# A change to a kernel

A Trainium2 kernel in raw Bass. Each change is traced through the code before it is run; then its result is given, and at the end why.

## The inputs

From the reference program:

~~~python
D_MODEL = 1024
BATCH = 1
SEQ = 512
DEPTH = 2
GRID_W = 64
CTX_LEN = 256
MLA_HEADS = 8
MLA_NOPE = 64
MLA_ROPE = 32
MLA_QK = MLA_NOPE + MLA_ROPE
MLA_V = 64
MLA_Q_RANK = 768
MLA_KV_RANK = 256
MLA_WIDTH = MLA_HEADS * MLA_V
MLA_SCALE = 1.0 / math.sqrt(MLA_QK)
NA_HEADS = 4
NA_HEAD_DIM = 64
NA_WIDTH = NA_HEADS * NA_HEAD_DIM
NA_WIN_R = 8
NA_WIN_C = 16
NA_SCALE = 1.0 / math.sqrt(NA_HEAD_DIM)
POOL_WINDOWS = (2, 4, 8, 16)
POOL_GROUPS = 4
POOL_GROUP_DIM = 64
POOL_WIDTH = POOL_GROUPS * POOL_GROUP_DIM
MIX_WIDTH = MLA_WIDTH + NA_WIDTH + POOL_WIDTH
IN_COLS = MLA_Q_RANK + MLA_KV_RANK + MLA_ROPE + 3 * NA_WIDTH + POOL_WIDTH
D_FF = 2816
N_MOD = 9
ROPE_BASE = 10000.0
Q_BLOCK = 128
EPS = 1e-6
kernel_name = "hybrid_mla_natten_pool_macaron_dit"
_drawn_inputs = setup_inputs
def setup_inputs(seed: int = 0) -> dict:
    key = jax.random.key(seed)
    ks = jax.random.split(key, 24)
    f32 = jnp.float32
    L = DEPTH
    def nrm(k, shape, s):
        return jax.random.normal(k, shape, f32) * s
    return {
        "x": nrm(ks[0], (BATCH, SEQ, D_MODEL), 1.0),
        "c": nrm(ks[1], (BATCH, D_MODEL), 1.0),
        "ctx": nrm(ks[2], (BATCH, CTX_LEN, D_MODEL), 1.0),
        "c_ctx": nrm(ks[3], (D_MODEL,), 1.0),
        "w_mod": nrm(ks[4], (L, D_MODEL, N_MOD * D_MODEL), 0.5 * D_MODEL ** -0.5),
        "b_mod": nrm(ks[5], (L, N_MOD * D_MODEL), 0.02),
        "w_ffn_gate": nrm(ks[6], (L, 2, D_MODEL, D_FF), D_MODEL ** -0.5),
        "w_ffn_up": nrm(ks[7], (L, 2, D_MODEL, D_FF), D_MODEL ** -0.5),
        "w_ffn_down": nrm(ks[8], (L, 2, D_FF, D_MODEL), D_FF ** -0.5),
        "w_in": nrm(ks[9], (L, D_MODEL, IN_COLS), D_MODEL ** -0.5),
        "g_cq": 1.0 + nrm(ks[10], (L, MLA_Q_RANK), 0.05),
        "w_q_up": nrm(ks[11], (L, MLA_Q_RANK, MLA_HEADS * MLA_QK), MLA_Q_RANK ** -0.5),
        "g_ckv": 1.0 + nrm(ks[12], (L, MLA_KV_RANK), 0.05),
        "w_kv_up": nrm(ks[13], (L, MLA_KV_RANK, MLA_HEADS * (MLA_NOPE + MLA_V)), MLA_KV_RANK ** -0.5),
        "g_mla_q": 1.0 + nrm(ks[14], (L, MLA_QK), 0.05),
        "g_mla_k": 1.0 + nrm(ks[15], (L, MLA_QK), 0.05),
        "g_na_q": 1.0 + nrm(ks[16], (L, NA_HEAD_DIM), 0.05),
        "g_na_k": 1.0 + nrm(ks[17], (L, NA_HEAD_DIM), 0.05),
        "na_rpb": nrm(ks[18], (L, NA_HEADS, 2 * NA_WIN_R - 1, 2 * NA_WIN_C - 1), 0.1),
        "w_pool": nrm(ks[19], (L, POOL_GROUPS, POOL_GROUP_DIM, POOL_GROUP_DIM), POOL_GROUP_DIM ** -0.5),
        "pool_scale": 1.0 + nrm(ks[20], (L, POOL_WIDTH), 0.05),
        "w_out": nrm(ks[21], (L, MIX_WIDTH, D_MODEL), MIX_WIDTH ** -0.5),
    }
def setup_inputs(seed=0):
    import zlib
    import numpy as np
    out = dict(_drawn_inputs(seed))
    spreads = {}
    factors = {'ctx': 3.042,
     'g_cq': 8.0,
     'g_ckv': 8.0,
     'g_mla_q': 8.0,
     'g_mla_k': 8.0,
     'g_na_q': 8.0,
     'g_na_k': 8.0,
     'na_rpb': 25.055,
     'pool_scale': 5.949}
    for name, (base, spread) in spreads.items():
        noise = np.random.default_rng([zlib.crc32(name.encode()), seed]).standard_normal(out[name].shape)
        drawn = base * np.exp(spread * noise) if base else spread * noise
        out[name] = __import__('jax').numpy.asarray(drawn.astype(out[name].dtype))
    for name, factor in factors.items():
        out[name] = (out[name] * factor).astype(out[name].dtype)
    return out
~~~

## The kernel

This version passes the check below. Parts that the changes do not touch are left out, as marked.

~~~python
from contextlib import ExitStack
import numpy as np
import concourse.bass as bass
from concourse import mybir
F32 = mybir.dt.float32
F32R = mybir.dt.float32r
ALU = mybir.AluOpType
ACT = mybir.ActivationFunctionType
AX_X = mybir.AxisListType.X
P = 128
D_MODEL = 1024
KD = D_MODEL // P
SEQ, CTX = 512, 256
TOK = SEQ + CTX
PARTS = ((0, SEQ), (SEQ, TOK))
DEPTH = 2
GRID_W = 64
MLA_HEADS, NOPE, ROPE, V_DIM = 8, 64, 32, 64
QK = NOPE + ROPE
Q_RANK, KV_RANK = 768, 256
MLA_SCALE = QK ** -0.5
NA_HEADS, NA_DIM, WIN_R, WIN_C = 4, 64, 8, 16
# ... lines 23 to 34 left out
RPB_R, RPB_C = 2 * WIN_R - 1, 2 * WIN_C - 1
BIAS_SLOTS = RPB_R - 1
STATS = 6
V_BMOD, V_GCQ, V_GCKV, V_PSC, V_GQ, V_GK, V_GNQ, V_GNK, V_C = 0, 72, 78, 80, 82, 83, 84, 85, 86
# ... lines 39 to 59 left out
UNITS = [units_of(l) for l in range(DEPTH)]
# ... lines 61 to 65 left out
PIECES = [("qn", KD, 2560, NA_WIDTH, c * P, P) for c in range(2)] + [("kn", KD, 0, NA_WIDTH, c * P, P) for c in range(2)] + \
# ... lines 67 to 69 left out
T_P = len(MIX_ORDER)
T_WO = T_P + len(PIECES)
PIECE_OF = {"qn": (0, 2, 2560, NA_WIDTH, NA_WIDTH, KD), "kn": (2, 4, 0, NA_WIDTH, NA_WIDTH, KD),
# ... lines 73 to 106 left out
    def half(self, plus=0, times=1):
# ... lines 108 to 134 left out
def program(nc, x, c, ctx_in, c_ctx, w_mod, b_mod, w_gate, w_up, w_down, w_in, g_cq, w_q_up, g_ckv, w_kv_up,
            g_mla_q, g_mla_k, g_na_q, g_na_k, na_rpb, w_pool, pool_scale, w_out,
            k_ident, k_cos, k_sin, k_invcnt, out, na_bias):
    with ExitStack() as ctx:
        def sem(name):
            return ctx.enter_context(nc.semaphore(name))
        base = (nc.sbuf_base + 63) // 64 * 64
        place = {}
        def sb(name, shape, dt, at=None, off=0):
            nonlocal base
            size = int(np.prod(shape[1:])) * 4
            if at is None:
                start, base = base, base + (size + 31) // 32 * 32
            else:
                start = place[at][0] + off
                assert off + size <= place[at][1] + 0, (name, off, size, place[at])
            place[name] = (start, size)
            return nc.alloc_sbuf_tensor_at(name, shape, dt, offset=start)
        xT = sb("xT", [P, KD, TOK], F32)
        sb("wring", [P, 2 * HALF * P + 2 * WREG], F32)
# ... lines 155 to 168 left out
        sb("sarea", [P, 2 * HALF * TOK], F32)
        s_hi = sb("s_hi", [P, HALF, TOK], F32R, "sarea", 0)
        s_lo = sb("s_lo", [P, HALF, TOK], F32R, "sarea", HALF * TOK * 4)
        sb("scratch", [P, 4 * TOK], F32)
# ... lines 173 to 183 left out
        turned = sb("turned", [P, 2, MLA_HEADS // 2 * ROPE], F32, "harea", (KD * TOK + 3 * HALF_Q) * 4)
        k_st = sb("k_st", [P, 3, MLA_HEADS * QK], F32, "wring", hi_at + 2304 * 4)
        RQ, RK = Q_RANK // P, KV_RANK // P
        cq_hi = sb("cq_hi", [P, RQ, TOK], F32R, "sarea", 0)
        cq_lo = sb("cq_lo", [P, RQ, TOK], F32R, "sarea", RQ * TOK * 4)
        ck_at = 2 * RQ * TOK * 4
        ck_hi = sb("ck_hi", [P, RK, TOK], F32R, "sarea", ck_at)
        ck_lo = sb("ck_lo", [P, RK, TOK], F32R, "sarea", ck_at + RK * TOK * 4)
# ... lines 192 to 199 stand in the diff
        wo_first = sb("wo_first", [P, 2, KD * P], F32, "sarea", 8 * TOK * 4)
        pu = sb("pu", [P, POOLW], F32, "sarea", na_at)
        pool_lo = sb("pool_lo", [P, TOK], F32R, "sarea", na_at)
        ps = [sb(f"ps{i}", [P, POOLW], F32, "sarea", na_at + (i + 1) * POOLW * 4) for i in range(2)]
        inv_cnt = sb("inv_cnt", [P, POOLW], F32, "sarea", na_at + 3 * POOLW * 4)
        pool_hi = sb("pool_hi", [P, TOK], F32R, "sarea", na_at + 4 * POOLW * 4)
        pt_hi, pt_lo = (sb(n, [P, TOK // P, 4, P], F32R, "wring", 4 * i * TOK * 4) for i, n in enumerate(("pt_hi", "pt_lo")))
        prob = sb("prob", [P, 3, TOK], F32, "wring", 8 * TOK * 4)
        att_set = [[sb(n, [P, TOK], F32R, at, off * TOK * 4) for n, at, off in places]
                   for places in ((("qs_hi0", "sarea", 8), ("qs_lo0", "sarea", 9), ("ks_hi0", "sarea", 10),
# ... lines 210 to 216 stand in the diff
        nstat = sb("nstat", [P, 2, TOK // P], F32)
        cos_t = sb("cos_t", [P, SEQ // P, ROPE], F32)
        sin_t = sb("sin_t", [P, SEQ // P, ROPE], F32)
        gain_r = sb("gain_r", [P, DEPTH, 2, ROPE], F32)
        turn = sb("turn", [P, 2, 2, SEQ // P, ROPE], F32, "mod_raw", 2 * TOK * 4)
        kr_t = sb("kr_t", [P, TOK // P, ROPE], F32, "mod_acc", 0)
        kr_n = sb("kr_n", [P, TOK // P, ROPE], F32, "mod_acc", TOK // P * ROPE * 4)
        kr_tmp = sb("kr_tmp", [P, SEQ // P, ROPE], F32, "mod_acc", 2 * (TOK // P) * ROPE * 4)
        u_stat = sb("u_stat", [P, 2, 4, MLA_HEADS], F32)
        c_stat = sb("c_stat", [P, 7, 8], F32)
        stat = sb("stat", [P, STATS, 3], F32)
        ident = sb("ident", [P, P], F32)
# ... lines 229 to 238 left out
        pair = [ctx.enter_context(nc.psum_tensor(f"pair{i}", [P, 1024], F32)) for i in range(2)]
        pmid = ctx.enter_context(nc.psum_tensor("pmid", [P, 1024], F32))
        psum2 = ctx.enter_context(nc.psum_tensor("psum2", [P, 1024], F32))
        mod_row_ps = [x[0:2, a:a + MOD_GROUP * P] for x in (pmid, psum2) for a in (0, 512)]
        x_loaded, const_loaded = sem("x_loaded"), sem("const_loaded")
# ... lines 244 to 250 left out
        mod_loaded, mod_step, mod_summed, mod_pair_read = (
            sem(f"mod_{k}") for k in ("loaded", "step", "summed", "pair_read"))
        mod_first_loaded = [sem(f"mod_first_loaded{i}") for i in range(START_MOD // MOD_GROUP)]
        mod_done, mod_row_act, mod_row_dve = sem("mod_done"), sem("mod_row_act"), sem("mod_row_dve")
        mod_turned, mod_started = sem("mod_turned"), sem("mod_started")
        mv_ready = sem("mv_ready")
        gate_ready = sem("gate_ready")
        n_sq, n_acc, n_sum, n_std, n_rstd = (sem(f"n_{k}") for k in ("sq", "acc", "sum", "std", "rstd"))
        n_bc, n_t, n_hi, n_lo = (sem(f"n_{k}") for k in ("bc", "t", "hi", "lo"))
        s_hi_done = sem("s_hi_done")
        bias_neg, bias_filled, bias_stored = sem("bias_neg"), sem("bias_filled"), sem("bias_stored")
        table_loaded, turn_ready = sem("table_loaded"), sem("turn_ready")
        inv_loaded = sem("inv_loaded")
        pads_set, pool_step, pool_hi_done, pool_lo_done = (
            sem(n) for n in ("pads_set", "pool_step", "pool_hi_done", "pool_lo_done"))
        c_sq, c_added, c_hi, c_sum, c_read, c_root = (sem(f"c_{k}") for k in ("sq", "added", "hi", "sum", "read", "root"))
        u_sq, u_sum, u_std, u_rec, u_t = (sem(f"u_{k}") for k in ("sq", "sum", "std", "rec", "t"))
        k_summed, k_refined = sem("k_summed"), sem("k_refined")
        kr_out, kr_sq, kr_sum, kr_turn = (sem(f"kr_{k}") for k in ("out", "sq", "sum", "turn"))
        q_part, q_turned, k_staged = sem("q_part"), sem("q_turned"), sem("k_staged")
# ... lines 271 to 278 stand in the diff
        s_lo_done = sem("s_lo_done")
        out_staged, out_stored = sem("out_staged"), [sem("out_stored0"), sem("out_stored1")]
        def load(eng, t, src, dst):
            if not (t.stride == 0 and t.const < 2):
                eng.wait_ge(w_lo_done, t.n(-1))
            eng.dma_start(dst, src).then_inc(w_loaded[t.odd], 16)
        def split_hi(eng, t, w, done, raw=w_raw):
# ... lines 286 to 290 left out
            eng.activation(w_hi[:, t.odd, 0:w], raw[:, t.odd, 0:w], ACT.Copy).then_inc(w_hi_done, 1)
        def split_lo(eng, t, w, raw=w_raw):
# ... lines 293 to 295 left out
            eng.tensor_tensor(w_lo[:, t.odd, 0:w], raw[:, t.odd, 0:w], w_hi[:, t.odd, 0:w].bitcast(F32),
                              ALU.subtract).then_inc(w_lo_done, 1)
# ... lines 298 to 301 left out
        def products(eng, outs, chunks, rhs, cols, before_chunk=None):
# ... lines 303 to 306 left out
            for k in range(chunks):
                if before_chunk:
                    before_chunk(k)
                first, end = k == 0, k == chunks - 1
# ... lines 311 to 321 left out
        def wtile(t, per=P):
# ... lines 323 to 357 left out
        def norm_std(eng, q):
# ... lines 359 to 363 left out
            eng.activation(nstat[:, 0, 0:m], n["psum"][:, 0:m], ACT.Sqrt, bias=eps[:, 0:1],
                           scale=1.0 / (n["chunks"] * P)).then_inc(n_std, 1)
# ... lines 366 to 429 left out
        for l in range(DEPTH):
            for b in range(3):
# ... lines 432 to 434 left out
                add_norm(chunks=KD, w=w, src=lambda k, w=w: x_chunk(k, w), psum=psum2, mods=mv_count,
                         scale=lambda k, p: mv[:, 0, k, p:p + 1], shift=lambda k, p: mv[:, 1, k, p:p + 1],
# ... lines 437 to 673 left out
        def mo(l, kind, c=0):
# ... lines 675 to 714 left out
        def unit_product(eng, l, u):
            kind, g, t = UNITS[l][u]
            o = uo(l, u)
            _, p_end, off, pitch, n, chunks = PIECE_OF[unit_key(UNITS[l][u])]
# ... lines 719 to 721 left out
            for k in range(chunks):
                ah, al = hi[:, k, t * P:(t + 1) * P], lo[:, k, t * P:(t + 1) * P]
                for c in range(0, n, 512):
                    m = min(512, n - c)
                    at, dst = off + k * pitch + c, pair[o.odd][:, c:c + m]
# ... lines 727 to 800 left out
        def y_cols(l):
            return q_cols(l)
        def mix_tile_load(eng, l, n):
            t = Nth(0, 1, MIX_T0[l] + n)
            if n >= T_P:
                kind, chunks, _, _, c0, m = PIECES[n - T_P]
# ... lines 807 to 831 left out
        def wo_load(eng, l, t, raw=w_raw):
# ... lines 833 to 835 left out
        def mix_sp(eng, l):
# ... lines 837 to 844 left out
            nb = att_chunks(l)
            eng.wait_ge(ev_act, EV_ACT[l + 1])
            eng.wait_ge(ev_dve, EV_DVE[l + 1])
            eng.wait_ge(bias_stored, 16 * bias_dmas)
# ... lines 849 to 860 stand in the diff
        def piece_views(l, p):
            _, chunks, off, pitch, c0, m = PIECES[p]
            t = Nth(0, 1, MIX_T0[l] + T_P + p)
            hi, lo = (x[:, off:off + chunks * pitch].rearrange("p (k m) -> p k m", k=chunks)[:, :, c0:c0 + m]
                      for x in (reg_hi, reg_lo))
            return t, w_raw[:, t.odd, 0:chunks * m].rearrange("p (k m) -> p k m", k=chunks), hi, lo
        def piece_hi(eng, l, p):
            t, raw, hi, _ = piece_views(l, p)
# ... lines 869 to 872 left out
            eng.activation(hi, raw, ACT.Copy).then_inc(w_hi_done, 1)
        def piece_lo(eng, l, p):
            t, raw, hi, lo = piece_views(l, p)
            eng.wait_ge(w_hi_done, t.n(1))
            eng.tensor_tensor(lo, raw, hi.bitcast(F32), ALU.subtract).then_inc(w_lo_done, 1)
# ... lines 878 to 886 left out
        def unit_heads(kind, o):
            if kind == "kv":
                return pair[o.odd][:, :].rearrange("p (h d) -> p h d", d=NOPE + V_DIM)[:, :, 0:NOPE]
            d = QK if kind == "q" else NA_DIM
# ... lines 891 to 898 stand in the diff
            t0 = MIX_T0[l]
            x_norm_act(eng, X_NORM[l, 1])
            for n, (kind, c) in enumerate(MIX_ORDER):
                t, outs = Nth(0, 1, t0 + n), mix_outs(l, n)
                if MIX_ORDER[n + 1:] and MIX_ORDER[n + 1][0] == "wpool":
                    eng.wait_ge(pool_step, pool_steps(l, MIX_ORDER[n + 1][1] + 1))
                    for a, b, at in pool_parts(l):
                        eng.activation(pool_hi[:, a:b], ps[0][:, at:at + b - a], ACT.Copy)\
                           .then_inc(pool_hi_done, 2 // len(pool_parts(l)))
                if kind in ("cq", "ckv"):
                    o = outs[0]
                    i, added, w, acc_x, hi, _, gain = latent(l, kind, c)
                    eng.wait_ge(acc_done, o.n(1))
                    if c == 0:
                        eng.activation(acc_x[:, 0:w], pair[o.odd][:, 0:w], ACT.Square).then_inc(c_sq, 1)
                    else:
                        if added >= 2:
                            eng.wait_ge(c_added, added - 1)
                        eng.activation(sq[:, added % 2, 0:w], pair[o.odd][:, 0:w], ACT.Square).then_inc(c_sq, 1)
# ... lines 918 to 924 left out
            for s in range(len(units) + 2):
                if s < len(units):
                    (kind, g, t), o, nu = units[s], uo(l, s), NORMED[l][s]
                    eng.wait_ge(acc_done, o.n(1))
                    if kind == "vn":
                        eng.activation(kr_t[:, t, :], pair[o.odd][:, NA_WIDTH:VN_PITCH], ACT.Copy).then_inc(kr_out, 1)
# ... lines 931 to 933 left out
                    else:
                        if s == 0:
                            eng.wait_ge(c_added, 6 * (l + 1))
                        if nu >= 2:
                            eng.wait_ge(u_sum, nu - 1)
# ... lines 939 to 945 stand in the diff
                    dst, gain = (q_f, V_GQ) if kind == "q" else (k_f, V_GK)
                    for b in range(TURNS[kind]):
                        h = 4 * (g + b)
                        eng.wait_ge(u_t, TURN_AT[l][s - 2] + b + 1)
                        eng.activation(dst[0:QK, h:h + 4, t * P:(t + 1) * P],
                                       turn_bank(l, s - 2, b)[0:QK, :].rearrange("p (h t) -> p h t", h=4), ACT.Copy,
                                       scale=vecs[0:QK, l, gain:gain + 1]).then_inc(ev_act, 1)
                if s < len(units) and units[s][0] != "vn":
# ... lines 954 to 958 left out
                    bias = eps[:, 0:1]
                    if kind == "q":
                        eng.wait_ge(c_read, C_READS * l + 1)
                        bias = c_stat[:, 0, t:t + 1]
                    elif kind == "kv":
                        bias = 0.0
                    eng.activation(u_stat[:, nu % 2, 1, 0:heads], u_stat[:, nu % 2, 0, 0:heads], ACT.Sqrt, bias=bias,
                                   scale=1.0 / (NA_DIM if kind in ("qn", "kn") else QK)).then_inc(u_std, 1)
                if s == 2:
                    eng.wait_ge(c_read, C_READS * l + 2)
                    eng.activation(c_stat[:, 2, 0:6], c_stat[:, 1, 0:6], ACT.Sqrt).then_inc(c_root, 1)
# ... lines 970 to 973 left out
                if s < len(units) and units[s] == ("kv", 0, 3):
                    eng.wait_ge(ev_act, EV_ACT[l + 1] - 2 * (TOK // P))
                    attention_split_hi(eng, l, 0, slice(0, 1))
            eng.wait_ge(ev_act, EV_ACT[l + 1])
            attention_split_hi(eng, l, 0, slice(1, 2))
# ... lines 979 to 985 stand in the diff
            for a, b in ((0, 3), (3, 4)):
                for i in steps(eng, a, b):
# ... lines 988 to 996 left out
        def mix_dve(eng, l):
# ... lines 998 to 1043 left out
            for s in range(len(units) + 2):
# ... lines 1045 to 1059 left out
                if s >= 2 and units[s - 2][0] in ("qn", "kn"):
                    kind_e, _, t_e = units[s - 2]
                    at, gain = (0, V_GNQ) if kind_e == "qn" else (2, V_GNK)
# ... lines 1063 to 1080 left out
                if s < len(units) and kind != "vn":
# ... lines 1082 to 1086 left out
                    if kind == "kv":
                        done = 3 * (TOK // P * l + t)
                        tmp = u_stat[:, nu % 2, 3, :]
                        eng.scalar_tensor_tensor(tmp, rec, -0.5 / QK, rec, ALU.mult, ALU.mult).then_inc(k_refined, 1)
                        eng.wait_ge(k_refined, done + 1)
                        eng.tensor_tensor(tmp, tmp, u_stat[:, nu % 2, 0, :], ALU.mult).then_inc(k_refined, 1)
                        eng.wait_ge(k_refined, done + 2)
                        eng.scalar_tensor_tensor(rec, tmp, 1.5, rec, ALU.add, ALU.mult).then_inc(k_refined, 1)
# ... lines 1095 to 1098 left out
                    if kind in ("qn", "kn"):
                        eng.tensor_tensor(na_st[:, i % 3, :].rearrange("p (h d) -> p h d", d=NA_DIM), unit_heads(kind, o),
                                          spread(NA_DIM), ALU.mult).then_inc(acc_free[o.odd], 1)
                    elif kind == "q":
                        eng.tensor_tensor(q_st[:, i % 3, :].rearrange("p (h d) -> p h d", d=QK), unit_heads(kind, o),
                                          spread(QK), ALU.mult).then_inc(acc_free[o.odd], 1)
                    else:
                        st = k_st[:, t % 3, :].rearrange("p (h d) -> p h d", d=QK)
                        eng.tensor_tensor(st[:, :, 0:NOPE], unit_heads(kind, o), spread(NOPE), ALU.mult).then_inc(k_staged, 1)
                        eng.wait_ge(kr_turn, l + 1)
# ... lines 1109 to 1116 stand in the diff
            attention_dve(eng, l)
            w, cols = y_cols(l)[-1][1], y_cols(l)
            split_lo(eng, Nth(0, 1, t0 + T_WO), KD * P, wo_first)
            eng.wait_ge(y_hi_done, KD * (l + 1))
            eng.tensor_tensor(h_lo[:, 5, 0:w], y_src(5, w), h_hi[:, 5, 0:w].bitcast(F32), ALU.subtract)\
# ... lines 1122 to 1138 left out
        PARTS_TURNED = [0, 5 + 3 * 2 * (SEQ // P)]
# ... lines 1140 to 1156 left out
        def turn_keys(eng, l):
            n, part = SEQ // P, PARTS_TURNED[l]
# ... lines 1159 to 1171 left out
        def turn_queries(eng, l):
            heads, part, first = MLA_HEADS // 2, PARTS_TURNED[l] + 5, first_unit(l, "q")
            for u, (kind, g, t) in enumerate(UNITS[l]):
# ... lines 1175 to 1188 left out
                table = turn[:, 0, 1, t, :].rearrange("p (a h d) -> p a h d", a=2, h=2)
# ... lines 1190 to 1195 left out
        def mix_pool(eng, l):
            done = pool_steps(l, 0)
            for c in range(2):
                first = mo(l, "pool", 0).const if c == 0 else mo(l, "y", 1).const + 1
# ... lines 1200 to 1230 left out
        def att_chunks(l):
            return 12 if l < DEPTH - 1 else 8
        ATT_C0 = [0, 6 * 12]
        ATT_SPLITS = 21
        def chunk_info(l, c):
            pair_n, c = divmod(c, att_chunks(l))
            per = att_chunks(l) // 2
            j, q0 = c // per, (c % per) * P
            kind, i = ("mla", pair_n) if pair_n < 4 else ("na", pair_n - 4)
            return kind, i, j, q0, (PARTS if q0 < SEQ else PARTS[1:])
        def n_chunks(l):
            return 6 * att_chunks(l)
        def att_group(l, c):
            kind, i, j, q0, _ = chunk_info(l, c)
            return (2 * i + j, q0 == 0) if kind == "mla" else (MLA_HEADS + i, q0 == 0 and j == 0)
        def group_first(l, g):
            per = att_chunks(l) // 2
            return g * per if g < MLA_HEADS else (MLA_HEADS + 2 * (g - MLA_HEADS)) * per
        GROUPS = MLA_HEADS + 2
        def splits(g, w=TOK):
            qh, ql, kh, kl = att_set[g % 2]
            if g < MLA_HEADS:
                return 2 * g, [(q_f[0:QK, g, 0:w], qh[0:QK, 0:w], ql[0:QK, 0:w]), (k_f[0:QK, g, :], kh[0:QK, :], kl[0:QK, :])]
            i = g - MLA_HEADS
            out = [(na_f[:, i, 0:w], qh[:, 0:w], ql[:, 0:w]), (na_f[:, i + 2, :], kh[:, :], kl[:, :])]
# ... lines 1256 to 1276 stand in the diff
            w = y_cols(l)[-1][1]
            eng.activation(h_hi[:, k, 0:w], y_src(k, w), ACT.Copy).then_inc(y_hi_done, 1)
        def wait_if(eng, semaphore, value):
            if value > 0:
                eng.wait_ge(semaphore, value)
        def attention_pe(eng, l):
            c0, n = ATT_C0[l], n_chunks(l)
# ... lines 1284 to 1289 stand in the diff
                    g, new = att_group(l, s)
                    qh, ql, kh, kl = att_set[g % 2]
                    rows = slice(0, QK) if kind == "mla" else slice(j * NA_DIM, (j + 1) * NA_DIM)
# ... lines 1293 to 1317 stand in the diff
                    kind, i, j, q0, keys = chunk_info(l, 2 * b)
# ... lines 1319 to 1338 stand in the diff
            for src, hi, lo in splits(g, q_width(l))[1][which]:
                eng.activation(hi, src, ACT.Copy).then_inc(a_hi, 1)
        def attention_act(eng, l):
            c0, n = ATT_C0[l], n_chunks(l)
            eng.wait_ge(ev_dve, EV_DVE[l + 1])
            def split(g):
                attention_split_hi(eng, l, g)
# ... lines 1346 to 1378 stand in the diff
                        eng.wait_ge(a_s, c0 + s)
                        split(g + 1)
        def attention_pool(eng, l):
            n, w = n_chunks(l), y_cols(l)[-1][1]
            def split(g):
                first, operands = splits(g, w)
                for m, (src, hi, lo) in enumerate(operands):
                    if g == 0 and m == 1:
                        continue
                    eng.wait_ge(a_hi, ATT_SPLITS * l + first + m + 1)
                    eng.tensor_tensor(lo, src, hi.bitcast(F32), ALU.subtract).then_inc(a_lo, 1)
            split(0)
            for s in range(n):
# ... lines 1392 to 1394 left out
                for k in y_split_at(l, s):
                    eng.wait_ge(y_hi_done, KD * l + Y_ORDER.index(k) + 1)
                    eng.tensor_tensor(h_lo[:, k, 0:w], y_src(k, w), h_hi[:, k, 0:w].bitcast(F32), ALU.subtract)\
                       .then_inc(y_lo_done, 1)
        def attention_dve(eng, l):
            c0, n = ATT_C0[l], n_chunks(l)
            src, hi, lo = splits(0)[1][1]
# ... lines 1402 to 1444 stand in the diff
        bias_dmas = 2 * (DEPTH * NA_HEADS + WIN_C - 1)
        o_final = O_END
        block = ctx.enter_context(nc.Block())
        def first_mod_load(eng, n):
            cols = slice(n * MOD_GROUP * P, (n + 1) * MOD_GROUP * P)
# ... lines 1450 to 1452 left out
        def _(sp):
            sp.dma_start(ident[:, :], k_ident).then_inc(const_loaded, 16)
# ... lines 1455 to 1493 left out
        def _(pool):
# ... lines 1495 to 1506 left out
            table = na_rpb.rearrange("l h r c -> (l h) r c")
            heads = DEPTH * NA_HEADS
            for par in range(2):
                slots = slice(1 - par, 1 - par + BIAS_SLOTS)
                for lh in steps(pool, 0, heads):
                    first, n = WIN_C // 2, GRID_W - WIN_C + 1
                    at = windows[par, lh, first, 0, 0]
                    dst = bass.AP(at.tensor, at.offset, [[BIAS_SLOTS * GRID_W + 1, n], [GRID_W, BIAS_SLOTS], [1, WIN_C]])
# ... lines 1515 to 1526 left out
        def _(pe):
# ... lines 1528 to 1553 left out
            for tc in range(SEQ // P):
# ... lines 1555 to 1559 left out
                for k in range(KD):
                    last = pe.transpose(pair[o % 2][:, k * P:(k + 1) * P], xT[:, k, tc * P:(tc + 1) * P],
                                        ident[:, :])
                last.then_inc(acc_done, 1)
        @block.scalar
# ... lines 1565 to 1570 stand in the diff
            act.wait_ge(const_set, 2)
            for o in range(DEPTH, N_START):
                act.wait_ge(acc_free[o % 2], o // 2 + 1)
            for k in range(KD):
                norm_square(act, X_NORM[0, 0], Nth(k, 0, k))
            for n in MOD_ORDER[1::2]:
                mod_row_wait(act, n)
                act.activation(mod_rows[0:2, n, :], mod_row_ps[n], ACT.Copy).then_inc(mod_row_act, 1)
# ... lines 1579 to 1590 left out
        def _(dve):
# ... lines 1592 to 1638 left out
def constants():
    ident = np.eye(P, dtype=np.float32)
# ... lines 1641 to 1671 left out
~~~

## The check

Each version is built for the chip and then run in the instruction-level simulator with its race detector on. The run must end, and the outputs must be finite and agree with the reference within bounds. A version can fail by a data race, a semaphore race, a deadlock, NaN or inf, wrong values, a read of memory that it has not written, or a refusal by the build. The simulator fills memory that was never written with NaN and refuses most reads of bytes that still belong to an earlier tile.

## Change 1, to the kernel above

~~~diff
--- before.py
+++ after.py
@@ -192,8 +192,7 @@
         na_at = ck_at + 2 * RK * TOK * 4
         na_f = sb("na_f", [P, 4, TOK], F32, "sarea", na_at)
         vn_f = sb("vn_f", [P, TOK // P, NA_WIDTH], F32, "sarea", na_at + 4 * TOK * 4)
-        v_hi = sb("v_hi", [P, TOK // P, MLA_HEADS * V_DIM], F32R, "sarea", 0)
-        v_lo = sb("v_lo", [P, TOK // P, MLA_HEADS * V_DIM], F32R, "sarea", 4 * TOK * 4)
+        v_both = sb("v_both", [P, TOK // P, MLA_HEADS, 2 * V_DIM], F32R, "sarea", 0)
         y_f = sb("y_f", [P, 6, TOK], F32, "harea", KD * TOK * 4)
         vn_hi = sb("vn_hi", [P, TOK // P, NA_WIDTH], F32R, "sarea", 14 * TOK * 4)
         vn_lo = sb("vn_lo", [P, TOK // P, NA_WIDTH], F32R, "sarea", na_at + 4 * TOK * 4)
@@ -210,7 +209,11 @@
                                    ("ks_lo0", "sarea", 11)),
                                   (("qs_hi1", "sarea", 12), ("qs_lo1", "sarea", 13), ("ks_hi1", "wring", 11),
                                    ("ks_lo1", "wring", 12)))]
+        ident_r = sb("ident_r", [P, P], F32R)
         na_tt = sb("na_tt", [P, 2, BIAS_SLOTS * GRID_W], F32, "scratch", 0)
+        na_lo = sb("na_lo", [P, 2, BIAS_SLOTS * GRID_W], F32R, "scratch", 0)
+        na_hi = sb("na_hi", [P, 2, BIAS_SLOTS * GRID_W], F32R, "wring", 13 * TOK * 4)
+        inv_sum = sb("inv_sum", [P, TOK], F32, "scratch", 3 * TOK * 4)
         mod_raw = sb("mod_raw", [P, KD, 2 * P], F32)
         mod_acc = sb("mod_acc", [P, 2, 2 * P], F32)
         yp_f = sb("yp_f", [P, 2, TOK], F32, "mod_raw", 0)
@@ -271,8 +274,10 @@
         ev_dve, ev_act = sem("ev_dve"), sem("ev_act")
         w_loaded_pool = sem("w_loaded_pool")
         a_hi, a_lo, v_hi_done = sem("a_hi"), sem("a_lo"), sem("v_hi_done")
-        a_s, a_max, a_exp, a_rsum, a_copied, a_t, a_pth, a_ptl, a_pv, a_out, a_bias = (
-            sem(f"a_{k}") for k in ("s", "max", "exp", "rsum", "copied", "t", "pth", "ptl", "pv", "out", "bias"))
+        a_s, a_max, a_exp, a_rsum, a_copied, a_t, a_pth, a_ptl, a_pv, a_out = (
+            sem(f"a_{k}") for k in ("s", "max", "exp", "rsum", "copied", "t", "pth", "ptl", "pv", "out"))
+        a_inv, a_scaled = sem("a_inv"), sem("a_scaled")
+        bias_hi_done, bias_lo_done, ident_ready = sem("bias_hi_done"), sem("bias_lo_done"), sem("ident_ready")
         a_latent_t, a_latent_hi, a_latent_lo = (sem(f"a_latent_{k}") for k in ("t", "hi", "lo"))
         tt_loaded = [sem("tt_loaded0"), sem("tt_loaded1")]
         y_hi_done, y_lo_done, y_last_done = sem("y_hi_done"), sem("y_lo_done"), sem("y_last_done")
@@ -849,12 +854,12 @@
             for i in range(2):
                 for j in range(2):
                     if i:
-                        eng.wait_ge(a_max, ATT_C0[l] + 4 * nb + (nb // 2) * (j + 1))
+                        eng.wait_ge(a_s, ATT_C0[l] + 4 * nb + (nb // 2) * j + SEQ // P)
                     eng.dma_start(na_tt[:, j, :], na_bias[l, 2 * i + j]).then_inc(tt_loaded[j], 16)
             eng.wait_ge(a_s, ATT_C0[l] + group_first(l, MLA_HEADS + 1))
             for j in range(2):
                 wo_load(eng, l, Nth(j, 1, MIX_T0[l] + T_WO), wo_first)
-            eng.wait_ge(a_out, (ATT_C0[l] + 6 * nb) // 2)
+            eng.wait_ge(a_scaled, 6 * (l + 1))
             for i in steps(eng, 1, KD // 2):
                 for j in range(2):
                     wo_load(eng, l, Nth(i, 2, MIX_T0[l] + T_WO + j))
@@ -891,8 +896,8 @@
             return pair[o.odd][:, 0:4 * d].rearrange("p (h d) -> p h d", d=d)
         def unit_values(o):
             return pair[o.odd][:, :].rearrange("p (h d) -> p h d", d=NOPE + V_DIM)[:, :, NOPE:]
-        def token_values(v, t):
-            return v[:, t, :].rearrange("p (h d) -> p h d", d=V_DIM)
+        def token_values(half, t):
+            return v_both[:, t, :, half * V_DIM:(half + 1) * V_DIM]
         def pool_parts(l):
             return ((0, SEQ, 2 * PAD + CTX), (SEQ, TOK, PAD))[:len(q_cols(l))]
         def mix_act(eng, l):
@@ -939,7 +944,7 @@
                         eng.activation(unit_squares(kind, nu), unit_heads(kind, o), ACT.Square).then_inc(u_sq, 1)
                     if kind == "kv":
                         eng.wait_ge(c_read, C_READS * l + 3)
-                        eng.activation(token_values(v_hi, t), unit_values(o), ACT.Copy, scale=c_stat[:, 3, t:t + 1])\
+                        eng.activation(token_values(0, t), unit_values(o), ACT.Copy, scale=c_stat[:, 3, t:t + 1])\
                            .then_inc(v_hi_done, 1)
                 if s >= 2 and units[s - 2][0] in ("q", "kv"):
                     kind, g, t = units[s - 2]
@@ -979,7 +984,7 @@
             attention_act(eng, l)
             w = y_cols(l)[-1][1]
             split_hi(eng, Nth(0, 1, t0 + T_WO), KD * P, None, wo_first)
-            eng.wait_ge(a_out, y_done(l, 5))
+            eng.wait_ge(a_scaled, y_done(l, 5))
             y_hi(eng, l, 5)
             split_hi(eng, Nth(0, 1, t0 + T_WO + 1), KD * P, None, wo_first)
             eng.preload_act_table_set("sqrt_and_others")
@@ -1109,8 +1114,8 @@
                         eng.tensor_tensor(st[:, :, NOPE:], kr_n[:, t, :].unsqueeze(1).broadcast_to([P, heads, ROPE]),
                                           spread(ROPE), ALU.mult).then_inc(k_staged, 1)
                         eng.wait_ge(v_hi_done, TOK // P * l + t + 1)
-                        eng.scalar_tensor_tensor(token_values(v_lo, t), unit_values(o), c_stat[:, 3, t:t + 1],
-                                                 token_values(v_hi, t).bitcast(F32), ALU.mult, ALU.subtract)\
+                        eng.scalar_tensor_tensor(token_values(1, t), unit_values(o), c_stat[:, 3, t:t + 1],
+                                                 token_values(0, t).bitcast(F32), ALU.mult, ALU.subtract)\
                            .then_inc(acc_free[o.odd], 1)
                 if s < len(units) and units[s] in SPLIT_AT:
                     piece_lo(eng, l, SPLIT_AT[units[s]])
@@ -1256,21 +1261,32 @@
             if i == 0:
                 out.append((vn_f[:, :, :], vn_hi[:, :, :], vn_lo[:, :, :]))
             return 2 * MLA_HEADS + 3 * i, out
-        def own_scores(l, c):
+        def biased(l, c):
             kind, _, _, q0, _ = chunk_info(l, c)
-            return kind == "mla" or q0 >= SEQ
+            return kind == "na" and q0 < SEQ
+        def bias_tables(l, c):
+            kind, i, j, _, _ = chunk_info(l, c)
+            return 4 * l + 2 * i + j + 1
+        def bias_at(l, s):
+            nb = att_chunks(l)
+            per = nb // 2
+            return {2: (0, 0), 4: (0, 1), 4 * nb + per + 2: (1, 0), 5 * nb + 2: (1, 1)}.get(s)
+        PROBS = [(pmid[:, 0:SEQ], pmid[:, SEQ:TOK]), (psum2[:, 0:SEQ], pmid[:, TOK:TOK + CTX])]
+        def probs_at(c, part):
+            return PROBS[c % 2][part]
+        weighted, inverse = psum2[:, 512:512 + 2 * P], psum2[:, 512 + 2 * P:1024]
+        def pair_ends(l, s):
+            nb = att_chunks(l)
+            return (s - 6) // nb if s >= 6 and (s - 6) % nb == nb - 2 else None
         def latent_parts(l, c):
             return sum(1 for layer in range(l + 1) for x in range(c if layer == l else n_chunks(layer))
                        if chunk_info(layer, x)[3] < SEQ)
-        def bias_steps(l, c):
-            return sum(2 for layer in range(l + 1) for x in range(c if layer == l else n_chunks(layer))
-                       if not own_scores(layer, x))
         Y_ORDER = [0, 1, 2, 3, 6, 7, 4, 5]
         def y_split_at(l, s):
             pair_n, at = divmod(s, att_chunks(l))
             return {1: [0], 2: [1], 3: [2], 4: [3, 6, 7], 5: [4]}.get(pair_n, []) if at == 7 else []
         def y_done(l, k):
-            return (ATT_C0[l] + (k + 1) * att_chunks(l)) // 2
+            return 6 * l + k + 1
         def y_src(k, w):
             return y_f[:, k, 0:w] if k < 6 else yp_f[:, k - 6, 0:w]
         def y_hi(eng, l, k):
@@ -1284,6 +1300,7 @@
             for u in (len(UNITS[l]) - 2, len(UNITS[l]) - 1):
                 eng.wait_ge(acc_free[uo(l, u).odd], read_out(uo(l, u)))
             eng.wait_ge(ev_act, EV_ACT[l + 1])
+            eng.wait_ge(ident_ready, 1)
             for s in range(n + 4):
                 if s < n:
                     kind, i, j, q0, keys = chunk_info(l, s)
@@ -1293,25 +1310,31 @@
                     if new:
                         eng.wait_ge(a_lo, ATT_SPLITS * l + splits(g)[0] + len(splits(g)[1]))
                     wait_if(eng, a_exp, c0 + s - 1)
+                    if biased(l, s):
+                        eng.wait_ge(bias_lo_done, bias_tables(l, s))
                     for a, b in keys:
                         dst, q = pair[s % 2][:, a:b], slice(q0, q0 + P)
                         eng.matmul(dst, qh[rows, q], kh[rows, a:b], start=True, stop=False)
                         eng.matmul(dst, qh[rows, q], kl[rows, a:b], start=False, stop=False)
+                        if biased(l, s) and a == 0:
+                            first = (BIAS_SLOTS // 2 - 1 - 2 * (q0 // P)) * GRID_W
+                            for table in (na_hi, na_lo):
+                                eng.matmul(dst, ident_r[:, :], table[:, j, first:first + SEQ], start=False, stop=False)
                         last = eng.matmul(dst, ql[rows, q], kh[rows, a:b], start=False, stop=True)
                     last.then_inc(a_s, 1)
                 if 2 <= s < n + 2:
                     c = s - 2
                     keys = chunk_info(l, c)[4]
                     eng.wait_ge(a_exp, c0 + c + 1)
-                    for part, (a, b) in enumerate(PARTS):
+                    for part, (a, b) in reversed(list(enumerate(PARTS))):
                         if a < keys[0][0]:
                             continue
                         if part == 0:
-                            wait_if(eng, a_latent_lo, latent_parts(l, c))
+                            wait_if(eng, a_latent_lo, latent_parts(l, c - 1))
                         else:
                             wait_if(eng, a_ptl, c0 + c)
                         for k in range(a // P, b // P):
-                            last = eng.transpose(pmid[:, k * P:(k + 1) * P], prob[:, c % 3, k * P:(k + 1) * P], ident[:, :])
+                            last = eng.transpose(probs_at(c, part)[:, k * P - a:(k + 1) * P - a], prob[:, c % 3, k * P:(k + 1) * P], ident[:, :])
                         last.then_inc((a_latent_t, a_t)[part], 1)
                 if s >= 4:
                     b, part = (s - 4) // 2, s % 2
@@ -1319,20 +1342,28 @@
                     kc = [k for k in range(TOK // P) if k * P >= keys[0][0]]
                     if part == 0:
                         eng.wait_ge(a_ptl, c0 + 2 * b + 2)
-                        wait_if(eng, a_out, c0 // 2 + b - 1)
+                        wait_if(eng, a_latent_lo, latent_parts(l, 2 * b + 2))
+                        wait_if(eng, a_out, c0 // 2 + b)
+                        wait_if(eng, a_inv, c0 // 2 + b)
                         eng.wait_ge(a_rsum, c0 + 2 * b + 2)
                         for h in range(2):
-                            at = (b % 2) * 512 + (2 + h) * P
-                            eng.matmul(psum2[:, at:at + P], stat[:, (2 * b + h) % STATS, 2:3].broadcast_to([P, P]),
+                            eng.matmul(inverse[:, h * P:(h + 1) * P], stat[:, (2 * b + h) % STATS, 2:3].broadcast_to([P, P]),
                                        ident[:, :], start=True, stop=True)
-                    vh, vl = (v_hi, v_lo) if kind == "mla" else (vn_hi, vn_lo)
-                    dst = psum2[:, (b % 2) * 512:(b % 2) * 512 + 2 * P].rearrange("p (c q) -> p c q", c=2)
+                    dst = weighted.rearrange("p (c q) -> p c q", c=2)
                     slots = slice(2 * (b % 2), 2 * (b % 2) + 2)
                     for k in kc[:len(kc) // 2] if part == 0 else kc[len(kc) // 2:]:
                         ph, pl = pt_hi[:, k, slots, :], pt_lo[:, k, slots, :]
-                        eng.matmul(dst, vh[:, k, i * P:(i + 1) * P], ph, start=k == kc[0], stop=False)
-                        eng.matmul(dst, vh[:, k, i * P:(i + 1) * P], pl, start=False, stop=False)
-                        last = eng.matmul(dst, vl[:, k, i * P:(i + 1) * P], ph, start=False, stop=k == kc[-1])
+                        first, end = k == kc[0], k == kc[-1]
+                        if kind == "mla":
+                            if first:
+                                eng.matmul(dst, v_both[:, k, 2 * i + j, :], ph, start=True, stop=False)
+                            last = eng.matmul(dst[0:V_DIM], v_both[:, k, 2 * i + j, 0:V_DIM], pl, start=False, stop=False)
+                            if not first:
+                                last = eng.matmul(dst, v_both[:, k, 2 * i + j, :], ph, start=False, stop=end)
+                        else:
+                            eng.matmul(dst, vn_hi[:, k, i * P:(i + 1) * P], ph, start=first, stop=False)
+                            eng.matmul(dst, vn_hi[:, k, i * P:(i + 1) * P], pl, start=False, stop=False)
+                            last = eng.matmul(dst, vn_lo[:, k, i * P:(i + 1) * P], ph, start=False, stop=end)
                     if part:
                         last.then_inc(a_pv, 1)
         def attention_split_hi(eng, l, g, which=slice(None)):
@@ -1346,33 +1377,41 @@
             for s in range(n + 5):
                 for k in y_split_at(l, s):
                     if k < 6:
-                        eng.wait_ge(a_out, y_done(l, k))
+                        eng.wait_ge(a_scaled, y_done(l, k))
                     y_hi(eng, l, k)
+                if s >= 6 and s % 2 == 0:
+                    b = (s - 6) // 2
+                    kind, i, j, q0, _ = chunk_info(l, 2 * b)
+                    r = slice(j * 64, j * 64 + 64)
+                    other = r if kind == "na" else slice(64 - j * 64, 128 - j * 64)
+                    eng.wait_ge(a_pv, c0 // 2 + b + 1)
+                    eng.activation(y_f[r, i if kind == "mla" else 4 + i, q0:q0 + 2 * P], weighted[other, :], ACT.Copy)\
+                       .then_inc(a_copied, 1)
+                    wait_if(eng, a_scaled, 6 * l + (2 * b) // att_chunks(l))
+                    eng.activation(inv_sum[r, q0:q0 + 2 * P], inverse[r, :], ACT.Copy).then_inc(a_inv, 1)
                 if 2 <= s < n + 2:
                     c = s - 2
                     if c >= 4:
                         eng.wait_ge(a_pv, c0 // 2 + (c - 4) // 2 + 1)
-                    for a, b in chunk_info(l, c)[4]:
+                    for a, b in reversed(chunk_info(l, c)[4]):
                         if a == 0:
                             eng.wait_ge(a_latent_t, latent_parts(l, c) + 1)
                         else:
                             eng.wait_ge(a_t, c0 + c + 1)
-                        eng.activation(pt_hi[:, a // P:b // P, c % 4, :], pmid[:, a:b].rearrange("p (k q) -> p k q", q=P),
+                        eng.activation(pt_hi[:, a // P:b // P, c % 4, :],
+                                       probs_at(c, int(a > 0)).rearrange("p (k q) -> p k q", q=P),
                                        ACT.Copy).then_inc(a_latent_hi if a == 0 else a_pth, 1)
-                if s >= 6 and s % 2 == 0:
-                    b = (s - 6) // 2
-                    kind, i, j, q0, _ = chunk_info(l, 2 * b)
-                    r, bank = slice(j * 64, j * 64 + 64), (b % 2) * 512
-                    eng.wait_ge(a_pv, c0 // 2 + b + 1)
-                    eng.activation(y_f[r, i if kind == "mla" else 4 + i, q0:q0 + 2 * P], psum2[r, bank:bank + 2 * P],
-                                   ACT.Copy).then_inc(a_copied, 1)
                 if s < n:
                     kind, i, j, q0, keys = chunk_info(l, s)
                     a, b = keys[0][0], TOK
                     eng.wait_ge(a_max, c0 + s + 1)
                     wait_if(eng, a_t, c0 + s - 2)
-                    eng.activation(prob[:, s % 3, a:b], pair[s % 2][:, a:b] if own_scores(l, s) else prob[:, s % 3, a:b],
-                                   ACT.Exp, bias=stat[:, s % STATS, 0:1], accum_out=stat[:, s % STATS, 1:2]).then_inc(a_exp, 1)
+                    wait_if(eng, a_latent_t, latent_parts(l, s - 2))
+                    eng.activation(prob[:, s % 3, a:b], pair[s % 2][:, a:b], ACT.Exp, bias=stat[:, s % STATS, 0:1], accum_out=stat[:, s % STATS, 1:2]).then_inc(a_exp, 1)
+                if bias_at(l, s):
+                    i, j = bias_at(l, s)
+                    eng.wait_ge(tt_loaded[j], 16 * (2 * l + i + 1))
+                    eng.activation(na_hi[:, j, :], na_tt[:, j, :], ACT.Copy).then_inc(bias_hi_done, 1)
                 if s < n:
                     g, new = att_group(l, s)
                     if new and g + 1 < GROUPS:
@@ -1402,43 +1441,46 @@
             eng.wait_ge(a_hi, ATT_SPLITS * l + 2)
             eng.tensor_tensor(lo, src, hi.bitcast(F32), ALU.subtract).then_inc(a_lo, 1)
             for s in range(n + 5):
+                if s >= 6 and s % 2 == 0:
+                    b = (s - 6) // 2
+                    kind, i, j, q0, _ = chunk_info(l, 2 * b)
+                    r = slice(j * 64, j * 64 + 64)
+                    y = y_f[r, i if kind == "mla" else 4 + i, q0:q0 + 2 * P]
+                    eng.wait_ge(a_copied, c0 // 2 + b + 1)
+                    if kind == "mla":
+                        eng.tensor_tensor(y, y, weighted[r, :], ALU.add).then_inc(a_out, 1)
+                    else:
+                        eng.sem_inc(a_out, 1)
+                k = pair_ends(l, s)
+                if k is not None:
+                    eng.wait_ge(a_out, (c0 + (k + 1) * att_chunks(l)) // 2)
+                    eng.wait_ge(a_inv, (c0 + (k + 1) * att_chunks(l)) // 2)
+                    w = y_cols(l)[-1][1]
+                    eng.tensor_tensor(y_f[:, k, 0:w], y_f[:, k, 0:w], inv_sum[:, 0:w], ALU.mult).then_inc(a_scaled, 1)
                 if s < n:
-                    kind, i, j, q0, keys = chunk_info(l, s)
-                    a, b = keys[0][0], TOK
-                    scores = pair[s % 2][:, a:b]
+                    a, b = chunk_info(l, s)[4][0][0], TOK
                     eng.wait_ge(a_s, c0 + s + 1)
-                    if not own_scores(l, s):
-                        first = (BIAS_SLOTS // 2 - 1 - 2 * (q0 // P)) * GRID_W
-                        if q0 == 0:
-                            eng.wait_ge(tt_loaded[j], 16 * (2 * l + i + 1))
-                        eng.wait_ge(a_t, c0 + s - 2)
-                        eng.tensor_tensor(prob[:, s % 3, 0:SEQ], pair[s % 2][:, 0:SEQ], na_tt[:, j, first:first + SEQ],
-                                          ALU.add).then_inc(a_bias, 1)
-                        eng.tensor_copy(prob[:, s % 3, SEQ:TOK], pair[s % 2][:, SEQ:TOK]).then_inc(a_bias, 1)
-                        eng.wait_ge(a_bias, bias_steps(l, s) + 2)
-                        scores = prob[:, s % 3, :]
-                    eng.tensor_reduce(stat[:, s % STATS, 0:1], scores, AX_X, ALU.max, negate=True).then_inc(a_max, 1)
+                    eng.tensor_reduce(stat[:, s % STATS, 0:1], pair[s % 2][:, a:b], AX_X, ALU.max, negate=True).then_inc(a_max, 1)
+                if bias_at(l, s):
+                    i, j = bias_at(l, s)
+                    eng.wait_ge(bias_hi_done, 4 * l + 2 * i + j + 1)
+                    eng.tensor_tensor(na_lo[:, j, :], na_tt[:, j, :], na_hi[:, j, :].bitcast(F32), ALU.subtract)\
+                       .then_inc(bias_lo_done, 1)
                 if 1 <= s <= n:
                     c = s - 1
                     eng.wait_ge(a_exp, c0 + c + 1)
                     if c >= STATS:
                         eng.wait_ge(a_pv, c0 // 2 + (c - STATS) // 2 + 1)
                     eng.reciprocal(stat[:, c % STATS, 2:3], stat[:, c % STATS, 1:2]).then_inc(a_rsum, 1)
-                if s >= 6 and s % 2 == 0:
-                    b = (s - 6) // 2
-                    kind, i, j, q0, _ = chunk_info(l, 2 * b)
-                    r, bank = slice(j * 64, j * 64 + 64), (b % 2) * 512
-                    y = y_f[r, i if kind == "mla" else 4 + i, q0:q0 + 2 * P]
-                    eng.wait_ge(a_copied, c0 // 2 + b + 1)
-                    eng.tensor_tensor(y, y, psum2[r, bank + 2 * P:bank + 4 * P], ALU.mult).then_inc(a_out, 1)
                 if 2 <= s < n + 2:
                     c = s - 2
-                    for a, b in chunk_info(l, c)[4]:
+                    for a, b in reversed(chunk_info(l, c)[4]):
                         if a == 0:
                             eng.wait_ge(a_latent_hi, latent_parts(l, c) + 1)
                         else:
                             eng.wait_ge(a_pth, c0 + c + 1)
-                        eng.tensor_tensor(pt_lo[:, a // P:b // P, c % 4, :], pmid[:, a:b].rearrange("p (k q) -> p k q", q=P),
+                        eng.tensor_tensor(pt_lo[:, a // P:b // P, c % 4, :],
+                                          probs_at(c, int(a > 0)).rearrange("p (k q) -> p k q", q=P),
                                           pt_hi[:, a // P:b // P, c % 4, :].bitcast(F32), ALU.subtract)\
                            .then_inc(a_latent_lo if a == 0 else a_ptl, 1)
         blocks = ["ff0", "mix0", "ff1", "ff2", "mix1", "ff3"]
@@ -1565,6 +1607,8 @@
         def _(act):
             for n in range(1, START_MOD // MOD_GROUP, 2):
                 first_mod_load(act, n)
+            act.wait_ge(const_loaded, 16)
+            act.activation(ident_r[:, :], ident[:, :], ACT.Copy).then_inc(ident_ready, 1)
             act.wait_ge(acc_free[0], 1)
             for j in range(2):
                 act.activation(cs[:, :, j], vecs[:, 0, V_C + j * KD:V_C + (j + 1) * KD], ACT.Silu).then_inc(cs_ready, 1)
~~~

### Trace

1. The diff, in order.
 - `v_both` replaces `v_hi`/`v_lo`, sarea 0 to 8·TOK words.
 - `ident_r` is new; `na_lo` lies on `na_tt`, `na_hi` in wring at 13·TOK, `inv_sum` in scratch at 3·TOK.
 - `a_bias` goes; `a_inv`, `a_scaled`, `bias_hi_done`, `bias_lo_done`, `ident_ready` come.
 - SP reloads tables on `a_s`, and loads wo on `a_scaled`.
 - `token_values`, the bias helpers, `PROBS`, `weighted`, `inverse` and `pair_ends` change.
 - PE adds bias matmuls, transposes context first, and packs the MLA value product.
 - ACT copies the output earlier and also copies `inverse`; DVE adds halves and scales once per head pair.
 - ACT builds `ident_r` at the start.

2. Space. `v_both` is 6·8·128·4 = 24576 bytes, which equals the two old halves. `na_hi` is 2·896·4 = 7168 bytes and ends at 39936 + 7168 = 47104. wring's size rests on omitted constants, and `sb` asserts the fit. `inv_sum` exactly fills the fourth quarter of scratch, and `na_tt` ends at 7168, below 9216.

3. Does `v_both` overwrite `cq_hi` too early, since tile 0 now covers floats 0..1023? The ACT line at `("kv", 0, 3)` waits for `EV_ACT[l + 1] - 2 * (TOK // P)`, so the only evictions left to the kv units are the last twelve and the q units precede them. A kv unit's `acc_done` follows the earlier q products, because matmuls complete in program order. That closes it.

4. Bias tables. At s=2 ACT waits `tt_loaded[0]` at 16·(2l+1) and writes `na_hi[:,0]`. DVE waits `bias_hi_done` 4l+1 and writes `na_lo` over `na_tt`, element on element. For i=1, j=0, SP waits `a_s` at c0+4nb+4, so chunks 4nb..4nb+3, the only biased ones of i=0, j=0, are finished. The split comes at s=4nb+per+2, before PE needs count 4l+3 at 5nb. For j=1 the load follows 4nb+per+4 and the split is at 5nb+2. `(0, 0)` is a non-empty tuple, so `if bias_at(l, s)` runs. For q0=0, `first` is 384 and the slice ends at 896; for q0=384 it is 0..512. All in bounds.

5. Is `ident_r` written from a loaded `ident`? ACT waits `const_loaded` 16 and SP increments it for `ident`. Whether another load shares that semaphore is in omitted lines. PE waits `ident_ready` 1.

6. Probability banks. Even chunks use pmid bank 0 and pmid[512:768]; odd ones use psum2 bank 0 and pmid[768:1024]. Both context parts lie in pmid bank 1. PE waits `a_ptl` c0+c before writing context c, so DVE has finished chunk c-1 there. For latent parts it waits `latent_parts(l, c - 1)`, chunk c-2 finished, the last user of that bank. Clean.

7. Prob slots. Context is now transposed first, so `a_t` no longer covers the latent part. The exp adds `a_latent_t` at `latent_parts(l, s - 2)`, chunk s-3 included. The value product likewise adds `a_latent_lo` up to 2b+2. Negative arguments give empty ranges. Closed.

8. Value product, psum2 bank 1. The `inverse` matmuls have start=True and clear the bank's bits, but they run before the `weighted` start in the same part 0. The transposes in between touch other banks. For MLA k=kc[0], the full product starts, then `dst[0:V_DIM]` adds hi·pl; later k add both. Rows 0..63 hold hi·(ph+pl), rows 64..127 lo·ph. With two key tiles, k=4 starts and k=5 stops. For j=0, ACT copies rows 64..127 to y rows 0..63, and DVE adds rows 0..63; j=1 mirrors it. Values are right.

9. Counts. b runs 0..35 in layer 0 (s=6..76) and c0//2 = 36 starts layer 1. PE waits `a_out` and `a_inv` at c0//2+b, so both readers have left the bank. Pair 0 is scaled at s=nb+4 and read by `y_hi` at nb+7; pair 5 at n+4, the last trip. ACT waits 6l+k before refilling `inv_sum`. For NA, `sem_inc` follows the `a_copied` wait, and the earlier add has already been awaited by PE before this product. No cycle appears: DVE at step s needs ACT's copies at s, and these need PE at s-1.

10. Do ACT and DVE meet in psum2 bank 1? `weighted` is psum2[512:768], `inverse` psum2[768:1024]: one 2 KiB bank. ACT issues `weighted[other, :]` with `a_copied`, then at once reads `inverse[r, :]` with `a_inv`. DVE waits only `a_copied` and reads `weighted[r, :]`. At b=0, r is partitions 0..63 on both: same bank, same two quadrants.

11. Is there an order between these two reads? ACT's extra wait is `a_scaled` at 6l + 0, which holds already in the first pair. `a_inv` is awaited by PE and by the scaling step, both later than DVE's add. Nothing orders them, and both become ready at nearly the same time. The Trainium skill's PSUM page says two different engines on one bank and quadrant collide even when both read and the columns are disjoint. The old lines had no such pair: after `a_copied` only DVE read that bank, as ACT's next copy used the other one. In NA chunks DVE does not read PSUM at this point, so the conflict belongs to the MLA chunks.

12. The remaining operands are legal: the add has one PSUM input, the scaling two SBUF inputs from partition 0, and the bias matmul two F32R operands.

13. The counters, values and lifetimes close. The one open fault is the unordered ACT and DVE access to psum2 bank 1, due at the first MLA output block. It is a read against a read, so a detector that counts only writes would let it through; that, and the unseen sharing of `const_loaded`, are the uncertainty. The forecast is a PSUM bank conflict.

Verdict before the run: it fails with a data race (chance of passing: 42 in 100).

### Result

The version failed with a data race.

~~~text
PsumBankConflict: PSUM bank conflict (core 0): DVE READ(psum2) and the earlier Activation READ(psum2) both use PSUM bank 7, partitions 0-31, and nothing orders them: the earlier instruction is Activation instruction #326 and engine DVE is only synchronized with Activation instructions through #325.
Prior Instruction I-13238 : ACT Activation out=[dt.float32@inv_sum_112_set:[[768, 64], [1, 256]]] in=[dt.float32@psum2_set+768:[[1024, 64], [1, 256]], 0, 1, 0] func=ActivationFunctionType.Copy  update:S[a_inv]++1
Current Instruction I-17102 : DVE TensorTensor wait:S[a_copied]>=1 out=[dt.float32@y_f_87_set:[[4608, 64], [1, 256]]] in=[dt.float32@y_f_87_set:[[4608, 64], [1, 256]], dt.float32@psum2_set+512:[[1024, 64], [1, 256]]] op=AluOpType.add  update:S[a_out]++1
Prior Instruction Traceback:
  File
~~~

## Trying a fix

Steps 10 and 11 found it: Activation #326 is the `inverse` copy (`a_inv`), while DVE's `a_copied` wait covers only #325 before its add in bank 7. The repair must put both ACT reads under `a_copied`; issuing the `inverse` copy first does so without another wait.

~~~diff
--- before.py
+++ after.py
@@ -1386,8 +1386,8 @@
                     other = r if kind == "na" else slice(64 - j * 64, 128 - j * 64)
                     eng.wait_ge(a_pv, c0 // 2 + b + 1)
+                    wait_if(eng, a_scaled, 6 * l + (2 * b) // att_chunks(l))
+                    eng.activation(inv_sum[r, q0:q0 + 2 * P], inverse[r, :], ACT.Copy).then_inc(a_inv, 1)
                     eng.activation(y_f[r, i if kind == "mla" else 4 + i, q0:q0 + 2 * P], weighted[other, :], ACT.Copy)\
                        .then_inc(a_copied, 1)
-                    wait_if(eng, a_scaled, 6 * l + (2 * b) // att_chunks(l))
-                    eng.activation(inv_sum[r, q0:q0 + 2 * P], inverse[r, :], ACT.Copy).then_inc(a_inv, 1)
                 if 2 <= s < n + 2:
                     c = s - 2
~~~

`a_copied` now belongs to the later ACT read, so DVE's add follows both. All counts stay. The `a_scaled` wait moves ahead of the copy, but the previous pair is scaled two DVE steps earlier and needs only earlier copies, so no cycle forms. PE still waits for `a_out` and `a_inv`. The remaining risk is a fault later in attention or in left-out lines that the early stop hid, which is modest. Chance of passing: 82 in 100.

The patched version passed the check.

The run confirms that the two reads, once ordered, pass the whole check, so no second fault showed; the patched version was not run on a chip. The patch cures the fault and keeps every part of the change. In NA blocks it also delays `a_copied`, though DVE's step behind that wait reads no PSUM. The repair need not put both ACT reads under `a_copied`, as the try says it must: a wait for `a_inv` before the MLA add would order DVE after the `inverse` copy as well. That form was not run.

## Why change 1 failed

Two engines may not use one PSUM bank and quadrant unordered, not even for two reads of different columns; the Trainium skill's PSUM page reports PSUM_COLLISION and wrong data on a chip when such reads overlap. Before the change, ACT's next read of the same bank came two blocks later, behind PE's `a_out` wait and its own `a_pv` wait, so DVE's read had ended by then.

The trace in hindsight. Steps 10 and 11 decided it, and they hold.

The numbers recount: `na_hi` ends at 47104, layer 0 has 36 output blocks (s=6 to 76), and pair 5 is scaled at n+4.

The first result settles step 13's doubt whether a read against a read is reported. The patched version passes with the `ident_r` lines of step 5 untouched, so the doubt over `const_loaded` did not fail the check. Steps 2, 3 and 5 rest partly on left-out lines: the size of wring, the order of UNITS, and the other users of `const_loaded`.

To carry over. When a change adds a second read of a PSUM bank on one engine, check that every access by another engine to the same bank and quadrant is ordered against each of the reads. A semaphore incremented at the first read does not cover the second; increment it after the last, give the other engine a further wait, or let the reading engine wait for the other engine's access before its second read. Different columns and read-only access do not excuse it.
